# A change to a kernel

A Trainium2 kernel in Tile. Each change is traced through the code before it is run; then its result is given, and at the end why.

## The inputs

From the reference program:

~~~python
D_MODEL = 1024
BATCH = 1
SEQ = 256
DEPTH = 2
DIFF_QK_DIM = 64
DIFF_V_DIM = 2 * DIFF_QK_DIM
N_DIFF_HEADS = (D_MODEL // 2) // DIFF_V_DIM
DIFF_WIDTH = N_DIFF_HEADS * DIFF_V_DIM
SG_GROUP_DIM = 128
N_SG_GROUPS = (D_MODEL // 2) // SG_GROUP_DIM
SG_WIDTH = N_SG_GROUPS * SG_GROUP_DIM
MIX_WIDTH = DIFF_WIDTH + SG_WIDTH
CHUNK = 128
QK_COLS = N_DIFF_HEADS * 2 * DIFF_QK_DIM
IN_COLS = 2 * QK_COLS + DIFF_WIDTH + 2 * SG_WIDTH
ROPE_THETA = 10000.0
Q_BLOCK = 128
N_EXPERT_GROUPS = 4
EXPERTS_PER_GROUP = 8
N_EXPERTS = N_EXPERT_GROUPS * EXPERTS_PER_GROUP
TOP_K_IN_GROUP = 2
D_EXPERT = 512
DEEPNORM_ALPHA = (2.0 * DEPTH) ** 0.25
DEEPNORM_BETA = (8.0 * DEPTH) ** -0.25
LN_EPS = 1e-5
ADA_SCALE = 0.1
kernel_name = "hymba_diffattn_sgmlp_hmoe_deepnorm"
~~~

The reference program's inputs, by name, type and shape:

~~~text
x: float32 [1, 256, 1024]
c: float32 [1, 1024]
w_ada: float32 [2, 1024, 6144]
b_ada: float32 [2, 6144]
w_in: float32 [2, 1024, 2560]
lambda_q1: float32 [2, 64]
lambda_k1: float32 [2, 64]
lambda_q2: float32 [2, 64]
lambda_k2: float32 [2, 64]
subln_g: float32 [2, 128]
sg_ln_g: float32 [2, 4, 128]
sg_ln_b: float32 [2, 4, 128]
w_spatial: float32 [2, 4, 128, 128]
b_spatial: float32 [2, 4, 128]
w_out: float32 [2, 1024, 1024]
ln1_g: float32 [2, 1024]
ln1_b: float32 [2, 1024]
w_group: float32 [2, 1024, 4]
b_group: float32 [2, 4]
w_router: float32 [2, 4, 1024, 8]
b_router: float32 [2, 4, 8]
w_gate: float32 [2, 32, 1024, 512]
w_up: float32 [2, 32, 1024, 512]
w_down: float32 [2, 32, 512, 1024]
ln2_g: float32 [2, 1024]
ln2_b: float32 [2, 1024]
~~~

## The kernel

This version passes the check below. Parts that the changes do not touch are left out, as marked.

~~~python
import math
from contextlib import ExitStack
import concourse.bass as bass
import concourse.tile as tile
from concourse import mybir
from concourse._compat import with_exitstack
F32 = mybir.dt.float32
BF16 = mybir.dt.bfloat16
I32 = mybir.dt.int32
AF = mybir.ActivationFunctionType
ALU = mybir.AluOpType
AX = mybir.AxisListType
PSUM = bass.MemoryType.PSUM
P = 128
# ... lines 15 to 29 left out
):
    nc = tc.nc
    V, S, G, T = nc.vector, nc.scalar, nc.gpsimd, nc.tensor
    L = w_in.shape[0]
    D = x.shape[2]
    NT = x.shape[1]
    NTC = NT // P
    KD = D // P
    DE = w_gate.shape[3]
    KF = DE // P
    NE = w_gate.shape[1]
    NG = w_group.shape[2]
# ... lines 42 to 53 left out
    const = ctx.enter_context(tc.tile_pool(name="const", bufs=1))
# ... lines 55 to 59 left out
        def tile(shape, dt, tag, name):
            return small_pool.tile(shape, dt, tag=tag, name=name, bufs=2 if tag in TWO else 1)
    rows = ctx.enter_context(tc.tile_pool(name="rows", bufs=1))
    pa = ctx.enter_context(tc.tile_pool(name="pa", bufs=2, space=PSUM))
    py = ctx.enter_context(tc.tile_pool(name="py", bufs=4, space=PSUM))
    pm = ctx.enter_context(tc.tile_pool(name="pm", bufs=2, space=PSUM))
# ... lines 66 to 72 left out
    ADA_COLS = {"s1": (0, 2048), "g1": (2048, 3072), "s2": (3072, 5120), "g2": (5120, 6144)}
    def add_ada(l, part, ks):
        c0, c1 = ADA_COLS[part]
        n = 2048 // (c1 - c0)
        for k in ks:
            add(("ada", l, part, k), w_ada[l].rearrange("(p k) f -> p k f", k=KD)[:, n * k:n * k + n, c0:c1])
    def add_in(l, secs, halves=(0, 1)):
        for s in secs:
            w = w_in[l][:, s * 512:(s + 1) * 512]
            w = w.rearrange("(p k) f -> p k f", k=KD) if l else w.rearrange("(k p) f -> p k f", k=KD)
            for hf in halves:
                add(("in", l, s, hf), w[:, 4 * hf:4 * hf + 4, :])
# ... lines 85 to 102 left out
    def add_experts(l):
# ... lines 104 to 110 left out
        for i, unit in enumerate(UNITS):
            for nm, w in (("gate", w_gate), ("up", w_up)):
                for part in in_parts(i):
                    for place, _, _ in unit:
                        add((nm, l, place, part), of(w, place, KD, part))
            for part in down_parts(i):
                for place, _, _ in unit:
                    add(("down", l, place, part), of(w_down, place, KF, *part))
    Q_, K_, V_, U_, VS_ = 0, 1, 2, 3, 4
    for l in range(L):
        if l == 0:
            for hf in (0, 1):
                add_first(hf)
# ... lines 124 to 131 stand in the diff
            add_ada(l + 1, "s1", range(4))
        add_in(l, [V_])
# ... lines 134 to 142 stand in the diff
    slots = [both[i // 2][:, i % 2 * 2048:i % 2 * 2048 + 2048] for i in range(RING)]
    free = list(range(RING))
    last = []
    def choose(whole):
        pairs = [i for i in free if i ^ 1 in free]
# ... lines 148 to 154 left out
    pos = {"issued": 0, "done": 0}
    later = []
    def pump(limit=RING):
        while pos["issued"] < len(stream) and pos["issued"] - pos["done"] < limit:
            key, src = stream[pos["issued"]]
# ... lines 160 to 178 left out
            v = both[got[0] // 2] if whole else slots[got[0]]
            if len(src.shape) == 4:
                v = v.rearrange("p (k s f) -> p k s f", s=src.shape[2], f=src.shape[3])
            else:
                v = v.rearrange("p (k f) -> p k f", f=src.shape[2])[:, 0:src.shape[1], :]
            for d, s_ in [(v[:, j], src[:, j]) for j in range(2)] if len(src.shape) == 4 else [(v, src)]:
# ... lines 185 to 193 stand in the diff
            free.extend(slot_of.pop(key))
            pos["done"] += 1
        pump()
    class Work:
        def __init__(self, name, sizes):
            self.stack, self.sizes, self.name = ExitStack(), sizes, name
            self.pool = self.stack.enter_context(tc.tile_pool(name=name, bufs=1))
        def tile(self, shape, dt, tag, name, bufs=None):
            return self.pool.tile(shape, dt, tag=tag, name=f"{name}_{self.name}", bufs=bufs or self.sizes.get(tag, 1))
# ... lines 203 to 208 left out
    X = const.tile([P, NTC, KD, P], F32, name="X")
    fp = front_pool(0)
    xin = fp.tile([P, NTC, D], F32, tag="hT", name="xin")
    def Xn(tci, half=None):
        v = X[:, tci] if half is None else X[:, tci, :, half * 64:(half + 1) * 64]
        return v.rearrange("t k p -> t p k")
    badac = const.tile([P, L, 6, KD], F32, name="badac")
    cos = const.tile([P, NTC, 32], F32, name="cos")
    sin = const.tile([P, NTC, 32], F32, name="sin")
    bad0 = fp.tile([2 * KD, P], F32, tag="zv", name="bad0")
    nc.sync.dma_start(bad0, b_ada[0, 0:2 * D].rearrange("(r p) -> r p", p=P))
# ... lines 220 to 226 stand in the diff
                    compare_op=ALU.not_equal, fill=1.0)
    identb = const.tile([P, P], BF16, name="identb")
    V.tensor_copy(identb, ident)
    minus = const.tile([P, P], BF16, name="minus")
    V.tensor_scalar_mul(minus, ident, -1.0)
# ... lines 232 to 248 left out
    def dma(dst, src):
        later.append((dst, src))
    lncol = const.tile([P, 4, L, KD], F32, name="lncol")
    assert L == 2
# ... lines 253 to 256 left out
    V.tensor_tensor(pick, ident[:, 0:32], ident[:, 64:96], op=ALU.add)
    V.tensor_tensor(pick3, pick, ident[:, 96:128], op=ALU.add)
    rws = const.tile([NROW, 1], F32, name="rws")
    G.memset(rws, ALPHA)
    for r in (R_LN2G + L - 1, R_LN2B + L - 1):
# ... lines 262 to 265 left out
    sublnc = const.tile([P, L], F32, name="sublnc")
    selg = const.tile([P, 2], F32, name="selg")
    selh = const.tile([P, 2], F32, name="selh")
    for i in range(2):
        V.tensor_tensor(selh[:, i:i + 1], ident[:, 32 * i:32 * i + 1], ident[:, 64 + 32 * i:65 + 32 * i], op=ALU.add)
    for i in range(2):
        V.tensor_tensor(selg[:, i:i + 1], ident[:, 64 * i:64 * i + 1], ident[:, 64 * i + 32:64 * i + 33], op=ALU.add)
    wrs = [const.tile([P, KD, NG + NE], F32, name=f"wr{l}") for l in range(L)]
    lam = const.tile([P, L], F32, name="lam")
# ... lines 275 to 277 left out
    def load_spatial(l, fp):
        wsp = fp.tile([P, 4, P], F32, tag="wT", name=f"wsp{l}")
        if l == 0:
            dma(wsp, w_spatial[l].rearrange("g t s -> t g s"))
# ... lines 282 to 284 left out
    def spatial_T(l, fp):
        wsp = stage.pop(("w", l))
        G.affine_select(wsp, wsp, pattern=[[0, 4], [-1, P]], base=0, channel_multiplier=1,
                        compare_op=ALU.is_ge, fill=0.0)
        ps = pm.tile([P, 4, P], F32, tag="m", name=f"wTps{l}")
        for g in range(4):
            T.transpose(ps[:, g, :], wsp[:, g, :], ident)
        S.copy(wsp, ps)
# ... lines 293 to 298 stand in the diff
        V.memset(rw, 0.0)
        dma(rw[R_LN1G:R_LN1G + L], ln1_g)
        dma(rw[R_LN1B:R_LN1B + L], ln1_b)
        dma(rw[R_LN2G:R_LN2G + L], ln2_g)
        dma(rw[R_LN2B:R_LN2B + L], ln2_b)
        dma(rw[R_ADA:R_ADA + 2 * L], b_ada.rearrange("l (h s d) -> (l h) s d", h=2, s=3)[:, 2, :])
        dma(rw[R_SG:R_SG + L, 0:512], sg_ln_g.rearrange("l g f -> l (g f)"))
        dma(rw[R_SG:R_SG + L, 512:1024], sg_ln_b.rearrange("l g f -> l (g f)"))
        dma(rw[R_BS:R_BS + 1], b_spatial.rearrange("(o l) g t -> o (l g t)", o=1))
        dma(sublnc, subln_g.rearrange("l (p o) -> p l o", o=1))
        rb = rw[R_RT:R_RT + 1, 0:L * (NG + NE)].rearrange("o (l n) -> o l n", l=L)
        dma(rb[:, :, 0:NG], b_group.rearrange("(o l) g -> o l g", o=1))
        dma(rb[:, :, NG:], b_router.rearrange("(o l) g e -> o l (g e)", o=1))
        gst = fp.tile([1, 2, 2, L * 64], F32, tag="gr", name="lamst")
        lst = [gst[:, i] for i in range(2)]
        for i, w in enumerate((lambda_q1, lambda_k1, lambda_q2, lambda_k2)):
            dma(lst[i // 2][:, i % 2, :], w.rearrange("(o l) f -> o (l f)", o=1))
        stage["lam"] = lst
        load_spatial(0, fp)
        for i, w in enumerate((ln1_g, ln1_b, ln2_g, ln2_b)):
            dma(lncol[:, i], w.rearrange("l (p k) -> p l k", k=KD))
        copies = []
        def reorder(l, rg, rr):
            G.tensor_copy(wrs[l][:, :, 0:NG], rg)
            G.tensor_copy(wrs[l][:, :, NG:].rearrange("p k (g e) -> p g k e", g=NG), rr)
        for l in range(L):
            st = fp.tile([P, 3 * P], F32, tag="aT", name=f"rst{l}")
            rg = st[:, 0:KD * NG].rearrange("p (k g) -> p k g", g=NG)
            dma(rg, w_group[l].rearrange("(p k) g -> p k g", k=KD))
            rr = st[:, P:P + KD * NE].rearrange("p (g k e) -> p g k e", g=NG, e=EG)
            dma(rr, w_router[l].rearrange("g (p k) e -> p g k e", k=KD))
            copies.append(lambda l=l, rg=rg, rr=rr: reorder(l, rg, rr))
        return copies
    def setup_compute():
        lst = stage.pop("lam")
        sm = const.tile([1, 2, L], F32, name="lamsm")
        for i in range(2):
            V.tensor_tensor(lst[i][:, 0, :], lst[i][:, 0, :], lst[i][:, 1, :], op=ALU.mult)
            V.tensor_reduce(sm[:, i, :], lst[i][:, 0, :].rearrange("o (l f) -> o l f", l=L), axis=AX.X, op=ALU.add)
        ex = const.tile([1, 2, L], F32, name="lamex")
        S.activation(ex, sm, AF.Exp)
        lr = const.tile([1, L], F32, name="lamrow")
        V.tensor_tensor(lr, ex[:, 1, :], ex[:, 0, :], op=ALU.subtract)
        for l in range(L):
            V.tensor_scalar_add(lr[:, l:l + 1], lr[:, l:l + 1], -lam_init(l))
        stage["lr"] = lr
    def setup_lambda():
        lr = stage.pop("lr")
        ps = pm.tile([P, 512], F32, tag="m", name="lamps")
        T.matmul(ps[:, 0:L], onec[0:1, :].to_broadcast([1, P]), lr, start=True, stop=True)
        V.tensor_copy(lam, ps[:, 0:L])
    def scale_rows(fp):
# ... lines 351 to 353 left out
        V.tensor_copy(four, ident[0:NROW, 0:32].unsqueeze(1).to_broadcast([NROW, 4, 32]))
# ... lines 355 to 374 left out
    S.preload_act_table_set(LNEXP)
    modc = const.tile([P, L, 4, KD], F32, name="modc")
    def ada_add(l, first, raw):
        src = 0 if first == 0 else 3
        V.tensor_tensor(modc[:, l, first:first + 2, :], raw, badac[:, l, src:src + 2, :], op=ALU.add)
    def ada_sum(l, part, folded, meanwhile=None):
        ps = pa.tile([P, 512], F32, tag="a", name=f"ada{l}_{part}")
        if folded:
            for j in range(4):
                T.matmul(ps[32 * j:32 * j + 32], onec.to_broadcast([P, 32]),
                         held["ada", l, part, 0][:, 0, j * 512:(j + 1) * 512], start=True, stop=folded == KD)
            done(("ada", l, part, 0))
        for k in range(folded, KD):
            for j in range(4):
                T.matmul(ps[32 * j:32 * j + 32], cs(k), held["ada", l, part, k][:, 0, j * 512:(j + 1) * 512],
                         start=(k == 0), stop=(k == KD - 1))
            done(("ada", l, part, k))
            if meanwhile:
                meanwhile(k)
        return ps
    def first_sum(cc, meanwhile=None):
        ps = pm.tile([P, 512], F32, tag="m", name=f"first{cc}")
# ... lines 397 to 406 left out
    def first_cols(cc, ps, pool, meanwhile=None):
        r = pool.tile([P, 512], F32, tag="t2", name=f"firstr{cc}")
        S.copy(r, ps)
        if meanwhile:
            meanwhile()
        tp = pm.tile([P, 512], F32, tag="m", name="firstT")[:, 0:8].rearrange("p (k s) -> p k s", s=2)
# ... lines 413 to 417 left out
    def ada_cols(l, first, ps, pool, tps=None):
        r = pool.tile([P, 512], F32, tag="t2", name=f"adar{l}_{first}")
        S.copy(r, ps)
        raw = small.tile([P, 2, KD], F32, tag="adaraw", name=f"adaraw{l}_{first}")
        for k0 in (0, 4):
            tp = (tps or pm).tile([64, 4, 2, 2, 32], F32, tag="s" if tps else "m", name="adaT")
            for k in range(4):
                T.transpose(tp[:, k].rearrange("p w h c -> p (w h c)"), r[:, k0 + k::KD], ident)
            for h in range(2):
                V.tensor_copy(raw[64 * h:64 * h + 64, :, k0:k0 + 4].rearrange("p w k -> p k w"),
                              tp[:, :, :, h, 0])
# ... lines 429 to 435 stand in the diff
                if k == 0:
                    yield V.tensor_scalar_mul(acc[:, c], w[:, c], csl[:, k:k + 1])
                else:
                    yield V.scalar_tensor_tensor(acc[:, c], w[:, c], csl[:, k:k + 1], acc[:, c],
                                                 op0=ALU.mult, op1=ALU.add)
            if k:
                done(("ada", l, part, k))
    def gate_sum(l, part, which, ps=None):
        if ps is None:
            ps = pa.tile([P, 512], F32, tag="a", name=f"gate{l}_{part}")
            for i in range(2):
                spread(ps[64 * i:64 * i + 32], R_ADA + 2 * l + which // 3, i * 512, 512, True, False)
            ks = range(0, KD // 2, 2)
        else:
            ks = range(KD // 2, KD, 2)
        for k in ks:
            w = held["ada", l, part, k // 2]
            for i in range(2):
                for j in range(2):
                    p0 = 64 * i + 32 * j
                    T.matmul(ps[p0:p0 + 32], cs(k + j), w[:, j, i * 512:(i + 1) * 512],
                             start=(k == 0 and j == 1), stop=(k == KD - 2))
            done(("ada", l, part, k // 2))
        return ps
    def gate_copy(l, which, ps, pool, tag="t2"):
        r = pool.tile([P, 512], F32, tag=tag, name=f"gr{l}_{which}")
        S.copy(r, ps)
        return r
    def gate_finish(full, r):
        for h in range(2):
            ps2 = pm.tile([P, 512], F32, tag="m", name="gtps")
            T.matmul(ps2, selg[:, h:h + 1].to_broadcast([P, P]), r, start=True, stop=True)
            S.activation(full[:, h * 512:(h + 1) * 512], ps2, AF.Identity, bias=onec)
    def rescale_step(h, r, op):
        ps = pm.tile([P, 512], F32, tag="m", name="rsps")
        spread(ps, r, h * 512, 512, True, True)
        for tci in range(NTC):
# ... lines 473 to 477 left out
    def affine_cols(l, sub):
        gc = small.tile([P, KD], F32, tag=f"gc{sub}", name=f"gc{l}_{sub}")
        bc = small.tile([P, KD], F32, tag=f"bc{sub}", name=f"bc{l}_{sub}")
        sh, sc = modc[:, l, 2 * sub, :], modc[:, l, 2 * sub + 1, :]
        V.tensor_scalar_add(gc, sc, 1.0)
        g, b = (lncol[:, 0, l], lncol[:, 1, l]) if sub else (lncol[:, 2, l - 1], lncol[:, 3, l - 1])
        V.tensor_tensor(bc, b, gc, op=ALU.mult)
        V.tensor_tensor(bc, bc, sh, op=ALU.add)
        V.tensor_tensor(gc, gc, g, op=ALU.mult)
        return gc, bc
    def rstd_of(dst, v, scale, shape, nm, meanwhile=None):
        ve = small.tile(shape, F32, tag="rs_v" + nm, name="rsv")
        V.tensor_scalar(ve, v, scale, EPS, op0=ALU.mult, op1=ALU.add)
        y = small.tile(shape, F32, tag="rs_y" + nm, name="rsy")
        S.activation(y, ve, AF.Ln)
        S.activation(y, y, AF.Exp, scale=-0.5)
# ... lines 494 to 505 left out
        V.tensor_tensor(dst, y, t, op=ALU.mult)
# ... lines 507 to 512 left out
    def normalise(tci):
        st = small.tile([P, 2, 6], F32, tag="bnst", name="bnst")
        flat = X[:, tci].rearrange("t k p -> t (k p)")
        for h in range(2):
            V.bn_stats(st[:, h, :], flat[:, h * 512:(h + 1) * 512])
        mu, rs = mean_rstd(st)
        V.tensor_scalar(flat, flat, mu, rs, op0=ALU.subtract, op1=ALU.mult)
    def normalise_psum(tci, ps, st):
        mu, rs = mean_rstd(st)
        nm = small.tile([P, 1], F32, tag="nm", name="nm")
        V.scalar_tensor_tensor(nm, mu, -1.0, rs, op0=ALU.mult, op1=ALU.mult)
        S.activation(Xn(tci, 1), ps[1].rearrange("t (p k) -> t p k", k=KD), AF.Identity, scale=rs, bias=nm)
        V.tensor_scalar(Xn(tci, 0), ps[0].rearrange("t (p k) -> t p k", k=KD), mu, rs,
                        op0=ALU.subtract, op1=ALU.mult)
    def transpose_X(pool, tag, tci, kk):
        ps = pool.tile([P, 4, P], F32, tag=tag, name="hTps")
        for k in range(4):
            T.transpose(ps[:, k, :], X[:, tci, kk + k, :], ident)
        return ps
    def make_hT(dst_k, gc, bc, tci, early=None, both=True):
        for kk in range(0, KD, 4):
            ps = early.pop((tci, kk)) if early else transpose_X(pm, "m", tci, kk)
            for i in range(4):
                k = kk + i
                dst = dst_k(k)[:, tci * P:(tci + 1) * P]
                if kk == 0 and both:
                    V.tensor_scalar(dst, ps[:, i, :], gc[:, k:k + 1], bc[:, k:k + 1], op0=ALU.mult, op1=ALU.add)
                else:
                    S.activation(dst, ps[:, i, :], AF.Identity, scale=gc[:, k:k + 1], bias=bc[:, k:k + 1])
    def mixing(l, fp, y_prev, sts):
        hT = fp.tile([P, KD, NT], F32, tag="hT", name="hT")
        def section(l, s, tci):
            ps = pa.tile([P, 512], F32, tag="a", name=f"sec{l}_{s}_{tci}")
            for k in range(KD):
                T.matmul(ps, hT[:, k, tci * P:(tci + 1) * P], held["in", l, s, k // 4][:, k % 4, :],
# ... lines 548 to 551 left out
        def half_section(s, tci, hf, ps):
            for k in range(4 * hf, 4 * hf + 4):
                T.matmul(ps, hT[:, k, tci * P:(tci + 1) * P], held["in", 0, s, hf][:, k % 4, :],
# ... lines 555 to 557 left out
        def half_hT(hf):
            for tci in range(NTC):
                ps = early.pop((tci, 4 * hf))
                for i in range(4):
                    k = 4 * hf + i
                    dst, sh, sc = hT[:, k, tci * P:(tci + 1) * P], modc[:, 0, 0, k:k + 1], modc[:, 0, 1, k:k + 1]
                    if i % 2:
                        S.activation(dst, ps[:, i, :], AF.Identity, scale=sc, bias=sh)
                    else:
                        V.tensor_scalar(dst, ps[:, i, :], sc, sh, op0=ALU.mult, op1=ALU.add)
        if l > 0:
            gc, bc = affine.pop(l)
# ... lines 570 to 580 stand in the diff
                     for s, pool, tag in ((Q_, pa, "a"), (K_, py, "s")) for tci in range(NTC)]
            (_, _, q0), (_, _, q1), (_, _, k0), (_, _, k1) = tiles
            for s, tci, ps in tiles[:3]:
                half_section(s, tci, 0, ps)
            fsum = first_sum(1)
            def rest_of_k1():
                half_section(K_, 1, 0, k1)
            first_cols(1, fsum, fp, rest_of_k1)
            half_hT(1)
            half_section(Q_, 0, 1, q0)
            for tci in range(NTC):
                G.tensor_scalar_mul(X[:, tci], X[:, tci], ALPHA)
        qk = fp.tile([P, 2, H, NT], F32, tag="qk", name="qk")
        rq = {}
        def rope(ps, which, tci):
# ... lines 596 to 604 left out
            V.tensor_tensor(a[:, :, 0, :], a[:, :, 0, :], b[:, :, 0, :], op=ALU.subtract)
            V.tensor_tensor(a[:, :, 1, :], a[:, :, 1, :], b[:, :, 1, :], op=ALU.add)
            rq[which, tci] = a.rearrange("t m h f -> t (m h f)")
        def qk_T(which, tci):
            a = rq.pop((which, tci))
            ps = pm.tile([P, H, P], F32, tag="m", name="qkTps")
            for h in range(H):
                T.transpose(ps[:, h, :], a[:, h * P:(h + 1) * P], ident)
            S.copy(qk[:, which, :, tci * P:(tci + 1) * P], ps)
        zv = fp.tile([P, NTC, 512], F32, tag="zv", name="zv")
        def vs_part(tci):
            ps = section(l, VS_, tci)
            S.activation(zv[:, tci, :], ps, AF.Gelu)
        def vs_stats():
            mv = small.tile([P, NTC, 4, 2], F32, tag="sgmv", name="sgmv")
            for tci in range(NTC):
                for g in range(4):
                    st = small.tile([P, 6], F32, tag="sgst", name="sgst")
                    V.bn_stats(st, zv[:, tci, g * P:(g + 1) * P])
                    V.bn_aggr(mv[:, tci, g, :], st)
# ... lines 625 to 628 left out
        def vs_norm(mv, rs):
            for tci in range(NTC):
                for g in range(4):
                    z = zv[:, tci, g * P:(g + 1) * P]
                    V.tensor_scalar(z, z, mv[:, tci, g, 0:1], rs[:, tci, g:g + 1], op0=ALU.subtract, op1=ALU.mult)
            for c0, op in ((0, ALU.mult), (512, ALU.add)):
                ps = pm.tile([P, 512], F32, tag="m", name="sgps")
# ... lines 636 to 640 left out
        def scores(h):
            s_ps = [py.tile([P, 512], F32, tag="s", name=f"s{h}_{m}") for m in range(2)]
            for qc in range(2):
# ... lines 644 to 647 left out
                for m in range(2):
                    T.matmul(s_ps[m][:, c1 - P:c1], identb, maskb, start=False, stop=True,
                             skip_group_check=True)
# ... lines 651 to 730 left out
        def fold_on(n):
            for _ in range(n):
                next(folds, None)
        if l == 0:
# ... lines 735 to 740 left out
            half_section(K_, 1, 1, k1)
            qk_T(0, 1)
            rope(k0, 1, 0)
        else:
            q1 = section(l, Q_, 1)
# ... lines 746 to 748 left out
            fold_on(6)
            k0 = section(l, K_, 0)
            qk_T(0, 1)
            rope(k0, 1, 0)
            fold_on(7)
            k1 = section(l, K_, 1)
        qk_T(1, 0)
        rope(k1, 1, 1)
        fold_on(8)
# ... lines 758 to 762 left out
        fold_on(8)
        S.preload_act_table_set(LNEXP)
        mv, rs = vs_stats()
        zu = fp.tile([P, 4, NT], F32, tag="zu", name="zu")
        folds_too = ada_fold(l + 1, "s1") if l + 1 < L else iter(())
# ... lines 768 to 780 left out
        fold_on(12)
# ... lines 782 to 784 left out
        S.preload_act_table_set(LNEXP)
# ... lines 786 to 789 left out
        scores(1)
        vv = fp.tile([P, NTC, 512], F32, tag="zv", name="vv")
        S.copy(vv[:, 0, :], section(l, V_, 0))
        a_T(0)
        scores(2)
# ... lines 795 to 800 stand in the diff
        gt1 = cg[:, 1, :]
        att(0)
        att(1)
        if l + 1 < L:
            gr1 = gate_copy(l, 2, gate_sum(l, "g1", 2, gate_sum(l, "g1", 2)), fp, "gr")
# ... lines 806 to 812 left out
        def wo(tci, h, hf):
            w = held["out", l, h, hf]
            if hf == 1:
                o_ps[tci].append(py.tile([P, 512], F32, tag="s", name=f"wo{tci}{h}"))
            for kk in range(4):
                T.matmul(o_ps[tci][h], (cat, zu)[hf][:, kk, tci * P:(tci + 1) * P], w[:, kk, :],
                         start=(hf == 1 and kk == 0), stop=(hf == 0 and kk == 3))
            if tci == NTC - 1:
                done(("out", l, h, hf))
# ... lines 822 to 848 stand in the diff
        xv = Xn(tci, h)
        V.tensor_tensor(xv, xv, t.rearrange("t (p k) -> t p k", k=KD), op=ALU.add)
    def one_hot_max(lg, shape, nm, res):
        red = shape[:-1] + [1]
        n = shape[-1]
# ... lines 854 to 860 left out
        yield V.tensor_reduce(m, lg, axis=AX.X, op=ALU.max)
        yield V.tensor_tensor(oh, lg, m.to_broadcast(shape), op=ALU.is_equal)
        yield V.tensor_tensor(oh, oh, d.to_broadcast(shape), op=ALU.mult)
        yield V.tensor_reduce(f, oh, axis=AX.X, op=ALU.max)
        yield V.tensor_tensor(oh, oh, f.to_broadcast(shape), op=ALU.is_equal)
    def routing(l, wr, fp):
        Xp = fp.tile([P, KD, 3 * NTC * P // 2], F32, tag="Xp", name="Xp")
        parts = Xp.bitcast(BF16).rearrange("t k (a c d) -> t a c k d", a=3, c=NTC)
        left = {}
        def part(a, tci):
            if a == 0:
                S.copy(parts[:, 0, tci], X[:, tci])
# ... lines 873 to 887 stand in the diff
        NL = NG + NE
        ps2 = pa.tile([P, 512], F32, tag="a", name="rt2")
        lgp = ps2[:, 0:NTC * NL].rearrange("p (c n) -> p c n", c=NTC)
        def logits(tci):
            spread(lgp[:, tci], R_RT, l * NL, NL, True, False)
            for k in range(KD):
                T.matmul(lgp[:, tci], hk(k)[:, tci * P:(tci + 1) * P], wr[:, k, :], start=False, stop=(k == KD - 1))
# ... lines 895 to 932 stand in the diff
        le2 = lgbig[:, :, NL:NL + NE].rearrange("p c (g e) -> p c g e", g=NG)
        rg, ra, rb = [], [], []
        both = lgbig[:, :, NL + NE:].rearrange("p c (g e) -> p c g e", g=NG)
        ge = small.tile(sh3, F32, tag="ge", name="ge")
        def experts_of_groups():
# ... lines 938 to 940 left out
            yield V.tensor_tensor(both, ra[1], rb[1], op=ALU.add)
        def group():
            yield from one_hot_max(gl, sh3, "g", rg)
            yield V.tensor_tensor(ge, gl, rg[0].to_broadcast(sh3), op=ALU.subtract)
        g1 = group()
        for _ in experts_of_groups():
            next(g1, None)
        goh = rg[1]
        S.activation(ge, ge, AF.Exp)
        mk = small.tile(sh4, BF16, tag="mk", name="mk")
        V.tensor_tensor(mk, both, goh.unsqueeze(3).to_broadcast(sh4), op=ALU.mult)
# ... lines 952 to 960 left out
        posm = small.tile([P, NTC, NE], F32, tag="posm", name="posm")
        V.scalar_tensor_tensor(posm, mkf, -OFF, pos_ps, op0=ALU.mult, op1=ALU.add)
        def rest(pool):
            dv = small.tile([P, NTC, NG], F32, tag="dv", name="dv")
            V.tensor_tensor(dv, rb[0].rearrange("p c g o -> p c (g o)"), ra[0].rearrange("p c g o -> p c (g o)"),
                            op=ALU.subtract)
            S.activation(dv, dv, AF.Exp)
            gp = small.tile([P, NTC, 1], F32, tag="gp", name="gp")
            V.tensor_reduce(gp, ge, axis=AX.X, op=ALU.add)
# ... lines 970 to 984 left out
        def places(comb, pc, pool, done_):
# ... lines 986 to 991 left out
            yield V.tensor_reduce(rr, one, axis=AX.X, op=ALU.add)
# ... lines 993 to 999 left out
            for i, (src, dst) in enumerate(((kr, key), (iota[:, FIXED:NE], rank))):
                V.tensor_tensor(prod[0:1], one[0:1], src[0:1].unsqueeze(1).to_broadcast([1, NR, NR]), op=ALU.mult)
                V.tensor_reduce(dst[0:1, FIXED:], prod[0:1], axis=AX.X, op=ALU.add)
                yield V.tensor_scalar_add(kt[:, i, :], dst[0:1, FIXED:], OFF)
            keys[l] = kt
            V.tensor_tensor(pc[:, 0:NTC + 1, :], pc[:, 0:NTC + 1, :],
                            more.unsqueeze(1).to_broadcast([P, NTC + 1, NE]), op=ALU.subtract)
# ... lines 1007 to 1009 left out
            V.tensor_reduce(cm, pc[:, NTC, :], axis=AX.X, op=ALU.max)
# ... lines 1011 to 1013 left out
            done_["over"] = ovc, ci
            for nm, src in (("pos", posm), ("comb", comb)):
                for tci in range(NTC):
                    yield V.tensor_tensor(prod, one, src[:, tci, FIXED:].unsqueeze(1).to_broadcast(sh), op=ALU.mult)
# ... lines 1018 to 1024 stand in the diff
        wu = mp.tile([P, KD, P], F32, tag="XT", name="ovu", bufs=3)
        wd = [mp.tile([P, 512], F32, tag=tag, name=f"ovd_{tag}", bufs=1) for tag in ("a", "aT")]
        aT = mp.tile([P, NT], F32, tag="sg", name="ova", bufs=1)
        t = mp.tile([P, 512], F32, tag="t2", name="ovt")
        gps, ups = [pa.tile([P, 512], F32, tag="a", name=f"ovp{i}") for i in range(2)]
        ps = pm.tile([P, 512], F32, tag="m", name="ovps")
        with tc.If(n > SLOTS):
            parts = Xp.bitcast(BF16).rearrange("t k (a c d) -> t a c k d", a=3, c=NTC)
            for k in range(KD):
                for tci in range(NTC):
                    for a in range(3):
                        T.matmul(ps[:, tci * P:(tci + 1) * P], parts[:, a, tci, k, :], identb,
                                 start=(a == 0), stop=(a == 2))
                S.activation(Xp[:, k, 0:NT], ps[:, 0:NT], AF.Identity, scale=gc[:, k:k + 1], bias=bc[:, k:k + 1])
            with tc.For_i(0, NE, 1) as e:
                for kk in range(KF):
                    f0 = kk * P
# ... lines 1042 to 1048 left out
                    for pp, w in ((gps, wg), (ups, wu)):
                        for k in range(KD):
                            T.matmul(pp[:, 0:NT], w[:, k, :], Xp[:, k, 0:NT], start=(k == 0), stop=(k == KD - 1))
                    S.activation(aT, gps[:, 0:NT], AF.Silu)
# ... lines 1053 to 1060 left out
    def last_rows(l, mp):
        fg = mp.tile([P, D], F32, tag="XT", name="fing", bufs=3)
        fb = mp.tile([P, D], F32, tag="Xp", name="finb")
        for row, r in ((fg, R_LN2G + l), (fb, R_LN2B + l)):
            for h in range(2):
                ps = pm.tile([P, 512], F32, tag="m", name="finps")
# ... lines 1067 to 1073 stand in the diff
            g = mp.tile([P, NTC, 2 * P], BF16, tag="G", name=f"G{q}")
            for u, unit in enumerate(UNITS[2 * q:2 * q + 2]):
                (p0, _, w), n = unit[0], len(unit)
                sh = [P, NTC, n, w]
                V.tensor_tensor(g[:, :, u * P:(u + 1) * P].rearrange("p c (e s) -> p c e s", s=w),
                                iota[:, 0:w].unsqueeze(1).unsqueeze(1).to_broadcast(sh),
                                posm[:, :, p0:p0 + n].unsqueeze(3).to_broadcast(sh), op=ALU.is_equal)
            Gs[q] = g
        def weights(q):
            t = mp.tile([P, NTC, 2 * P], F32, tag="W", name=f"W{q}")
# ... lines 1084 to 1091 left out
        def gather(q, js=(0, 1)):
            g = Gs[q]
            nj = len(js)
            for j in js:
                XTs[2 * q + j] = mp.tile([P, KD, P], F32, tag="XT", name=f"XT{2 * q + j}", bufs=3)
            for kk in range(0, KD, 2):
                ps = pm.tile([P, 2, 2, P], F32, tag="m", name="gps")[:, :, 0:nj, :]
                for k in (kk, kk + 1):
                    for a in range(3):
                        for tci in range(NTC):
                            T.matmul(ps[:, k - kk].rearrange("p j s -> p (j s)"), parts[:, a, tci, k, :],
                                     g[:, tci, js[0] * P:(js[-1] + 1) * P], start=(a == 0 and tci == 0), stop=(a == 2 and tci == NTC - 1))
                for k in (kk, kk + 1):
                    for i, j in enumerate(js):
                        dst = XTs[2 * q + j][:, k, :]
                        if kk % 4 == 0:
                            V.tensor_scalar(dst, ps[:, k - kk, i, :], gc[:, k:k + 1], bc[:, k:k + 1],
                                            op0=ALU.mult, op1=ALU.add)
                        else:
                            S.activation(dst, ps[:, k - kk, i, :], AF.Identity,
                                         scale=gc[:, k:k + 1], bias=bc[:, k:k + 1])
        y = [[py.tile([P, 512], F32, tag="s", name=f"y{tci}{h}") for h in range(2)] for tci in range(NTC)]
        wts, eos, fin = {}, {}, None
        st = small.tile([P, NTC, 2, 6], F32, tag="bnst2", name="bnst2")
        def proj(i, nm):
            xt = XTs[i]
            ps = pa.tile([P, 512], F32, tag="a", name=f"{nm}{i}")
            for k in range(KD):
                part = next(q for q in in_parts(i) if q[0] <= k < q[1])
                for place, c0, w in UNITS[i]:
                    T.matmul(ps[c0:c0 + w], xt[:, k, c0:c0 + w],
                             held[nm, l, place, part][:, k - part[0], :], start=(k == 0), stop=(k == KD - 1))
                if k == part[1] - 1:
                    done(*[(nm, l, place, part) for place, _, _ in UNITS[i]])
            return ps
        def scatter(i, tci, hs=(0, 1)):
            wt, eo = wts[i], eos[i]
            for h in hs:
                T.matmul(y[tci][h], wt[:, tci, :], eo[:, h, :],
                         start=(i == 0), stop=(i == NU - 1))
        def add_x():
            for tci in range(NTC):
                for h in range(2):
                    T.matmul(y[tci][h], ident, Xn(tci, h), start=False, stop=False)
        def w_T(i):
            w = Ws[i // 2]
            ps = pm.tile([P, NTC, P], F32, tag="m", name="wtps")
            for tci in range(NTC):
                T.transpose(ps[:, tci, :], w[:, tci, (i % 2) * P:(i % 2 + 1) * P], ident)
            t = mp.tile([P, NTC, P], F32, tag="wt", name=f"wt{i}", bufs=1)
            S.copy(t, ps)
# ... lines 1143 to 1151 stand in the diff
        placed = {}
        sort = places(comb, pc, mp, placed)
        def sort_on(until):
            while until not in placed and next(sort, None) is not None:
                pass
        sort_on("over")
        for i in range(NU):
            gps = proj(i, "gate")
            sg = mp.tile([P, 512], F32, tag="sg", name=f"sg{i}", bufs=1)
            S.activation(sg, gps, AF.Silu)
# ... lines 1162 to 1169 left out
            a = mp.tile([P, 512], F32, tag="a", name=f"act{i}", bufs=1)
            V.tensor_tensor(a, sg, ups, op=ALU.mult)
            if i == 0:
                gate_finish(gt2, gr)
                gather(0, (1,))
            if i % 2 == 0 and i // 2 + 1 < NQ:
                if i == 0:
                    sort_on("pos")
# ... lines 1178 to 1180 left out
            ps = pm.tile([P, KF, P], F32, tag="m", name="atps")
            for kk in range(KF):
                T.transpose(ps[:, kk, :], a[:, kk::KF], ident)
            aT = mp.tile([P, KF, P], F32, tag="aT", name=f"eaT{i}", bufs=1)
# ... lines 1185 to 1195 left out
            eo = mp.tile([P, 2, 512], F32, tag="eo", name=f"eo{i}", bufs=1)
            eos[i] = eo
            dps = [pm.tile([P, 512], F32, tag="m", name="dps") for h in range(2)]
            for part in down_parts(i):
                ks, cs_ = part
                for kk in range(*ks):
                    for h in range(cs_[0] // 512, cs_[1] // 512):
                        c0 = h * 512 - cs_[0]
                        for place, s0, w in UNITS[i]:
                            T.matmul(dps[h][s0:s0 + w], aT[:, kk, s0:s0 + w],
                                     held["down", l, place, part][:, kk - ks[0], c0:c0 + 512],
                                     start=(kk == 0), stop=(kk == KF - 1))
                done(*[("down", l, place, part) for place, _, _ in UNITS[i]])
# ... lines 1209 to 1211 left out
                if last and part == ((0, 2), (512, 1024)):
                    for tci in range(NTC):
                        scatter(i, tci, (0,))
                    for tci in range(NTC):
                        V.bn_stats(st[:, tci, 0, :], y[tci][0])
            if i == NU - 3:
                rescale(R_LN1G + l, R_LN1B + l)
            if i == NU - 2:
                spill(l, gc, bc, Xp, *placed["over"], gt2, mp)
                add_x()
                if l + 1 == L:
                    fin = last_rows(l, mp)
                if l + 1 < L:
                    affine[l + 1] = affine_cols(l + 1, 0)
# ... lines 1226 to 1232 stand in the diff
    early, affine = {}, {}
    for l in range(L):
        if l == 0:
            copies = setup_loads(fp)
            pump()
            for f in copies:
                f()
            def x_in():
                for tci in range(NTC):
                    (V.tensor_copy if tci else S.copy)(X[:, tci], xin[:, tci].rearrange("t (p k) -> t k p", k=KD))
            bad0T = const.tile([P, 2, KD], F32, name="bad0T")
            def first_X(m):
                if m == 1:
                    ps = pm.tile([P, 512], F32, tag="m", name="badT")
                    T.transpose(ps[:, 0:2 * KD], bad0, ident[0:2 * KD, 0:2 * KD])
                    V.tensor_copy(bad0T.rearrange("p s k -> p (s k)"), ps[:, 0:2 * KD])
                    x_in()
                elif m == 2:
                    for kk in (0, 4):
                        for tci in range(NTC):
                            ps = py.tile([P, 4, P], F32, tag="s", name="hTps")
                            for k in range(4):
                                T.transpose(ps[:, k, :], xin[:, tci, (kk + k) * P:(kk + k + 1) * P], ident)
                            early[tci, kk] = ps
            first_cols(0, first_sum(0, first_X), fp)
            del xin
        else:
            fp = front_pool(l)
            load_spatial(l, fp)
# ... lines 1262 to 1269 stand in the diff
            for tci in range(NTC):
                V.bn_aggr(mv[:, tci, :], sts[tci])
            rs = small.tile([P, NTC], F32, tag="frs", name="frs")
            os = [mp.tile([P, D], F32, tag="XT", name=f"o{tci}", bufs=3) for tci in range(NTC)]
            pieces = [(tci, h, slice(h * 512, (h + 1) * 512)) for tci in range(NTC) for h in range(2)]
            def centre():
                for tci, h, cs in pieces:
                    yield V.scalar_tensor_tensor(os[tci][:, cs], y[tci][h], mv[:, tci, 0:1], fg[:, cs],
                                                 op0=ALU.subtract, op1=ALU.mult)
            centred = centre()
            rstd_of(rs, mv[:, :, 1], 1.0, [P, NTC], "fin", centred)
            for _ in centred:
                pass
            for tci, h, cs in pieces:
                o = os[tci][:, cs]
                V.scalar_tensor_tensor(o, o, rs[:, tci:tci + 1], fb[:, cs], op0=ALU.mult, op1=ALU.add)
                (nc.sync if h else S).dma_start(out[0, tci * P:(tci + 1) * P, cs], o)
        mp.stack.close()
_INS = ['x', 'c', 'w_ada', 'b_ada', 'w_in', 'lambda_q1', 'lambda_k1', 'lambda_q2', 'lambda_k2', 'subln_g',
# ... lines 1289 to 1320 left out
~~~

## The check

Each version is built for the chip and then run in the instruction-level simulator with its race detector on. The run must end, and the outputs must be finite and agree with the reference within bounds. A version can fail by a data race, a semaphore race, a deadlock, NaN or inf, wrong values, a read of memory that it has not written, or a refusal by the build. The simulator fills memory that was never written with NaN and refuses most reads of bytes that still belong to an earlier tile. Tile gives a tile its slot at its first write; tiles of one tag take their slots in the order in which the code first writes them, while other ready work may be reordered; a deadlock over slots is found when the kernel is built.

## Change 1, to the kernel above

~~~diff
--- before.py
+++ after.py
@@ -124,8 +124,10 @@
                 add_in(l, [Q_, K_], (hf,))
             add_in(l, [VS_])
         if l > 0:
-            add_ada(l, "g1", range(4))
-            add_in(l, [Q_, K_, VS_])
+            add_ada(l, "g1", range(2))
+            add_in(l, [Q_])
+            add_ada(l, "g1", range(2, 4))
+            add_in(l, [K_, VS_])
         add_ada(l, "s2", range(4 if l == 0 else 8))
         add_in(l, [U_])
         if l + 1 < L:
@@ -134,9 +136,8 @@
         if l + 1 < L:
             add_ada(l, "g1", range(4))
             add_ada(l + 1, "s1", range(4, 8))
+            add_ada(l, "s2", range(4, 8))
         add_out(l)
-        if l == 0:
-            add_ada(l, "s2", range(4, 8))
         add_ada(l, "g2", range(4))
         add_experts(l)
     both = [ring.tile([P, 8 * 512], F32, tag=f"w{i}", name=f"w{i}") for i in range(RING // 2)]
@@ -185,9 +186,10 @@
                 nc.sync.dma_start(d, s_, **cond)
             held[key] = v
             pos["issued"] += 1
-            for d, s_ in later[:3]:
-                nc.sync.dma_start(d, s_)
-            del later[:3]
+            if pos["issued"] >= 12:
+                for d, s_ in later[:3]:
+                    nc.sync.dma_start(d, s_)
+                del later[:3]
     def done(*keys):
         for key in keys:
             held.pop(key)
@@ -220,7 +222,6 @@
     pump(4)
     for tci in range(NTC):
         nc.sync.dma_start(xin[:, tci, :], x[0, tci * P:(tci + 1) * P, :])
-    nc.sync.dma_start(badac, b_ada.rearrange("l (s p k) -> p l s k", s=6, k=KD))
     ident = const.tile([P, P], F32, name="ident")
     G.memset(ident, 0.0)
     G.affine_select(ident, ident, pattern=[[-1, P]], base=0, channel_multiplier=1,
@@ -293,6 +294,7 @@
         return wsp
     def setup_loads(fp):
         dma(cos, rope_cos.rearrange("(c p) f -> p c f", p=P))
+        dma(badac, b_ada.rearrange("l (s p k) -> p l s k", s=6, k=KD))
         dma(sin, rope_sin.rearrange("(c p) f -> p c f", p=P))
         rw = fp.tile([NROW, D], F32, tag="zu", name="rw")
         stage["rw"] = rw
@@ -429,7 +431,7 @@
         ada_add(l, first, raw)
     def ada_fold(l, part):
         acc = held["ada", l, part, 0][:, 0, :]
-        for k in range(4 if (l, part) == (0, "s2") else KD):
+        for k in range(KD):
             w = held["ada", l, part, k][:, 0, :]
             for j in range(4):
                 c = slice(j * 512, (j + 1) * 512)
@@ -570,11 +572,12 @@
             gsum1 = gate_sum(l, "g1", 2)
             normalise_psum(0, y_prev[0], sts[0])
             make_hT(lambda k: hT[:, k], gc, bc, 0, early)
-            gate_sum(l, "g1", 2, gsum1)
+            V.bn_stats(sts[1][:, 1, :], y_prev[1][1])
             normalise_psum(1, y_prev[1], sts[1])
             q0 = section(l, Q_, 0)
+            make_hT(lambda k: hT[:, k], gc, bc, 1, early)
+            gate_sum(l, "g1", 2, gsum1)
             gr1 = gate_copy(l, 2, gsum1, fp, "gr")
-            make_hT(lambda k: hT[:, k], gc, bc, 1, early)
         else:
             half_hT(0)
             tiles = [(s, tci, pool.tile([P, 512], F32, tag=tag, name=f"sec0_{s}_{tci}"))
@@ -795,6 +798,8 @@
         a_T(1)
         scores(3)
         S.copy(vv[:, 1, :], section(l, V_, 1))
+        if l == 0:
+            fold_on(6)
         ovs = [py.tile([P, 512], F32, tag="s", name=f"att{qc}").rearrange("t (h d) -> t h d", h=H) for qc in range(NTC)]
         cg = fp.tile([P, 2, D], F32, tag="hT", name="cg")
         cat = cg[:, 0, :].rearrange("p (h t) -> p h t", h=H)
@@ -822,27 +827,30 @@
         ats = [att_norm(ovs[tci], tci) for tci in range(NTC)]
         ovs.clear()
         fold_too(6)
-        asum2 = None
         for tci in range(NTC):
             for h in range(2):
                 wo(tci, h, 1)
-            if l > 0 and tci == 0:
-                asum2 = ada_sum(l, "s2", KD)
-            elif l > 0:
-                ada_cols(l, 2, asum2, fp)
             att_T(tci, ats[tci])
             fold_too(8 if tci == 0 else 0)
+            fold_on(0 if tci == 0 else 6)
         ats.clear()
-        asum = None
+        asum = asum2 = None
         for tci in range(NTC):
             for h in range(2):
                 if tci == 0 and h == 0 and l + 1 < L:
                     asum = ada_sum(l + 1, "s1", 8)
                 elif tci == 0 and h == 1 and l + 1 < L:
                     ada_cols(l + 1, 0, asum, fp)
+                elif tci == 1 and h == 0:
+                    asum2 = ada_sum(l, "s2", KD)
+                elif tci == 1 and h == 1:
+                    ada_cols(l, 2, asum2, fp)
                 wo(tci, h, 0)
                 residual(tci, h, o_ps[tci][h], gt1, fp)
-            normalise(tci)
+                if tci == 0 and h == 0:
+                    fold_on(4)
+            if tci == 0:
+                normalise(0)
     def residual(tci, h, ps, gt, pool):
         t = pool.tile([P, 512], F32, tag="t2", name="res")
         V.tensor_tensor(t, ps, gt[:, h * 512:(h + 1) * 512], op=ALU.mult)
@@ -873,15 +881,15 @@
                 return
             for h in range(2):
                 k = slice(4 * h, 4 * h + 4)
-                S.copy(parts[:, a, tci, k], left[tci][h].rearrange("t (k d) -> t k d", k=4))
-        def subtract(a, tci):
-            if a == 0:
-                left[tci] = [py.tile([P, 512], F32, tag="s", name=f"left{tci}{h}") for h in range(2)]
-            for h in range(2):
+                S.copy(parts[:, a, tci, k], left[tci, h].rearrange("t (k d) -> t k d", k=4))
+        def subtract(a, tci, hs=(0, 1)):
+            for h in hs:
                 k = slice(4 * h, 4 * h + 4)
                 if a == 0:
-                    T.matmul(left[tci][h], ident, X[:, tci, k, :], start=True, stop=False)
-                T.matmul(left[tci][h], minus, parts[:, a, tci, k], start=False, stop=True, skip_group_check=(a > 0))
+                    pool, tag = ((py, "s"), (pm, "m"))[tci]
+                    left[tci, h] = pool.tile([P, 512], F32, tag=tag, name=f"left{tci}{h}")
+                    T.matmul(left[tci, h], ident, X[:, tci, k, :], start=True, stop=False)
+                T.matmul(left[tci, h], minus, parts[:, a, tci, k], start=False, stop=True, skip_group_check=(a > 0))
         hTs = [fp.tile([P, KD // 2, NT], F32, tag="XT", name=f"hT{i}") for i in range(2)]
         def hk(k):
             return hTs[k // 4][:, k % 4]
@@ -895,38 +903,29 @@
         for kk in (0, 4):
             early[0, kk] = transpose_X(pm, "m", 0, kk)
         part(0, 0)
-        if l == 0:
-            asum2 = ada_sum(l, "s2", KD // 2)
-            ada_cols(l, 2, asum2, fp, py)
-            gc, bc = affine_cols(l, 1)
-            subtract(0, 0)
-            make_hT(hk, gc, bc, 0, early)
-            part(1, 0)
-        else:
-            gc, bc = affine_cols(l, 1)
-            make_hT(hk, gc, bc, 0, early, both=False)
-            subtract(0, 0)
-            gsum = gate_sum(l, "g2", 5)
-            part(1, 0)
+        gc, bc = affine_cols(l, 1)
+        make_hT(hk, gc, bc, 0, early, both=False)
+        gsum = gate_sum(l, "g2", 5)
+        subtract(0, 0)
+        normalise(1)
         for kk in (0, 4):
-            early[1, kk] = transpose_X(pm, "m", 1, kk)
+            early[1, kk] = transpose_X(py, "s", 1, kk)
         make_hT(hk, gc, bc, 1, early)
         part(0, 1)
+        part(1, 0)
         logits(0)
-        subtract(1, 0)
         logits(1)
         lgbig = fp.tile([P, NTC, NL + 2 * NE], F32, tag="wt", name="lgbig")
         lg = lgbig[:, :, 0:NL]
         V.tensor_copy(lg, lgp)
         subtract(0, 1)
+        subtract(1, 0)
+        part(1, 1)
         part(2, 0)
-        part(1, 1)
-        if l == 0:
-            gsum = gate_sum(l, "g2", 5)
-        else:
-            gate_sum(l, "g2", 5, gsum)
+        gate_sum(l, "g2", 5, gsum)
         subtract(1, 1)
         part(2, 1)
+        gr = gate_copy(l, 5, gsum, fp)
         gl = lg[:, :, 0:NG]
         sh3, sh4 = [P, NTC, NG], [P, NTC, NG, EG]
         le = lg[:, :, NG:].rearrange("p c (g e) -> p c g e", g=NG)
@@ -1018,7 +1017,7 @@
                     yield V.tensor_reduce(src[:, tci, FIXED:], prod, axis=AX.X, op=ALU.add)
                 done_[nm] = True
         hTs.clear()
-        return gc, bc, Xp, posm, rest, places, gsum
+        return gc, bc, Xp, posm, rest, places, gr
     def spill(l, gc, bc, Xp, ovc, ci, gt, mp):
         n = nc.values_load(ci[0:1, 0:1], min_val=0, max_val=NT + 32)
         wg = Xp[:, :, NT:NT + P]
@@ -1067,7 +1066,7 @@
                 spread(ps, r, h * 512, 512, True, True)
                 (V.tensor_copy if h else S.copy)(row[:, h * 512:(h + 1) * 512], ps)
         return fg, fb
-    def experts(l, gc, bc, Xp, posm, rest, places, gsum, mp):
+    def experts(l, gc, bc, Xp, posm, rest, places, gr, mp):
         Gs, Ws, XTs = {}, {}, {}
         parts = Xp.bitcast(BF16).rearrange("t k (a c d) -> t a c k d", a=3, c=NTC)
         def selection(q):
@@ -1143,9 +1142,6 @@
             wts[i] = t
         selection(0)
         gather(0, (0,))
-        if l == 0:
-            gate_sum(l, "g2", 5, gsum)
-        gr = gate_copy(l, 5, gsum, mp)
         comb, pc = rest(mp)
         gt2 = rows.tile([P, D], F32, tag="row", name=f"gt{l}")
         weights(0)
@@ -1226,7 +1222,8 @@
         S.preload_act_table_set(LNEXP)
         for tci in range(NTC):
             scatter(NU - 1, tci, (1,))
-            V.bn_stats(st[:, tci, 1, :], y[tci][1])
+            if tci == 0 or l + 1 == L:
+                V.bn_stats(st[:, tci, 1, :], y[tci][1])
         sts = [st[:, tci] for tci in range(NTC)]
         return y, sts, fin
     y, sts = None, None
@@ -1262,8 +1259,8 @@
         mixing(l, fp, y, sts)
         fp.stack.close()
         mp = moe_pool(l)
-        gc, bc, Xp, posm, rest, places, gsum = routing(l, wrs[l], mp)
-        y, sts, fin = experts(l, gc, bc, Xp, posm, rest, places, gsum, mp)
+        gc, bc, Xp, posm, rest, places, gr = routing(l, wrs[l], mp)
+        y, sts, fin = experts(l, gc, bc, Xp, posm, rest, places, gr, mp)
         if l + 1 == L:
             fg, fb = fin
             mv = small.tile([P, NTC, 2], F32, tag="fmv", name="fmv")
~~~

### Trace

1. The diff in order.
 - Stream, `l > 0`: g1 is split around Q.
 - Stream, `l == 0`: s2 keys 4..7 move in front of `add_out(l)`.
 - `pump`: side DMAs from `later` go out only once `pos["issued"] >= 12`.
 - `badac` load: moved from a direct DMA into `later`, second in the list.
 - `ada_fold`: 8 keys for every part, so layer 0's s2 is folded whole.
 - Layer 1 opening: the `bn_stats` of `y_prev[1][1]` arrives here; the second `gate_sum` moves after `q0`; `make_hT` for chunk 1 moves in front of it and of `gr1`.
 - Mixing: extra `fold_on(6)`, `fold_on(0/6)`, `fold_on(4)`; `asum2` moves among the second-half `wo` calls; `normalise(1)` leaves.
 - Routing: `left` is keyed `(tci, h)`, chunk 1 in pm "m"; `early[1, kk]` goes to py "s"; one order for both layers; `gr` is made here.
 - Experts and call sites: `gsum` becomes `gr`; the last `bn_stats` is skipped for `tci == 1` in layer 0.

2. Stream split for layer 1. `gate_sum(l, "g1", 2)` pops keys 0 and 1 (`range(0, KD // 2, 2)`). `section(l, Q_, 0)` reads Q. The second `gate_sum` pops keys 2 and 3. The new order matches that use; `q1` reads Q again later, which only holds Q's slots longer. No g1 or Q key is read before its place in the stream.

3. Does layer 0's fold read s2 keys 4..7 before they are issued? If `add_first` adds four items per half, which its unprinted body does not confirm, the order is: first and Q/K 1–12, VS 13–14, s2 15–18, U 19–20, s1 21–24, V 25–26, g1 27–30, s1 31–34, s2 keys 4..7 35–38. The printed shared calls are `fold_on(8)`, `fold_on(8)`, `fold_on(12)`, so key 4 is first read on call 17. By then 12 first and Q/K items, two VS items and s2 keys 1..3 are done, U not counted: 17 done. Item 35 then needs RING of at least 18. The RING value and the U lines are left out.

4. Is the fold finished before `ada_sum(l, "s2", KD)`? It yields 8 × 4 = 32 times, and a 33rd `next` runs the last `done`. Layer 0 gets at least 28 + 6 + 6 + 4 = 44 calls before `asum2`. With `folded == KD` the matmul has `start=True, stop=True`, the k loop is empty, and key 0 is released by `done(("ada", l, part, 0))`. Layer 1 has 6 + 7 + 8 + 8 + 12 = 41 earlier calls, so the moved sum is complete there too.

5. `later`. The printed `dma` calls are: cos, badac, sin (3); eight into `rw`; `sublnc` (1); `rb` (2); lambda (4); `wsp` (1); `lncol` (4); routers (4). The sum is 27, or nine groups of three. Then `pump()` runs and `for f in copies: f()` reads the router staging tiles, which are last in the list. Are they written by then? Nothing is done yet, so `pump` stops at RING issues. Groups leave at issues 12 to 20, so issue 20 sends entries 25–27. The copies are covered if RING is at least 20. A smaller ring would leave `rg` or `rr` unwritten when read. RING's line is left out and a full space sum cannot be formed. The first four `pump(4)` issues precede the list in either version, so the old code needed only RING 13 and does not settle it. This stays open.

6. `badac`: its reader is `ada_add`, first printed on layer 0's s2 path at the end of mixing. Layer 0's first columns have `bad0T`. Many issues lie between, so the second entry is written long before.

7. Layer 1 opening. pa has two slots: `gsum1`, then `q0`. The next pa tile, `q1`, comes after `gr1` has copied `gsum1`. `gsum1`'s open accumulation is in its own bank, so Q's start flag does not clear its bits; the Trainium skill's PSUM page limits that clearing to one bank and the written quadrants. `sts[1][:, 1, :]` is written before `normalise_psum(1, ...)` reads both halves, and half 0 was written at the end of the experts.

8. Mixing tail. `asum` and `asum2` take pa one after the other, each copied by `ada_cols`, whose transposes use pm. The four `o_ps` fill py and need no fifth slot. `normalise(0)` follows both chunk 0 residuals.

9. Routing slots. pm: two `early[0, kk]`, released by `make_hT(..., 0, ...)`. py: `left[0, 0]`, `left[0, 1]`, then two `early[1, kk]`: exactly four, the `o_ps` having been read by the residuals. pm then serves `left[1, 0]` and `left[1, 1]`, held to `part(2, 1)`; no printed pm tile lies between. pa: `gsum` and `rt2`, the latter read by `V.tensor_copy(lg, lgp)`, the former by `gate_copy`. No cycle follows.

10. Routing values. `normalise(1)` precedes `transpose_X(py, "s", 1, kk)` and `part(0, 1)`. Per chunk the order is part 0, subtract 0, part 1, subtract 1, part 2: chunk 0's `subtract(1, 0)` comes after `part(1, 0)`, and chunk 1's after `part(1, 1)`. Each residue has its own bank, so `start=True` in another cannot disturb it. `make_hT` finds both early tiles, popping one per `kk`. PSUM is read only by ScalarE and VectorE.

11. `gr` now sits in mp tag "t2" from routing to `gate_finish(gt2, gr)`. The printed "t2" users in between are none; `ovt` in `spill` comes later. g2 keys 2 and 3 follow keys 0 and 1 in the stream. `proj`'s pa tiles find `gsum` already copied.

12. Weighing: the slot orders, fold counts and residue sequences close on printed lines. The riskiest access is the read of the router staging tiles in `copies`. The line that must close it is `if pos["issued"] >= 12:` with 27 entries sent by issue 20; it holds for a ring of 20 or more, and would be an unwritten read otherwise. No printed line shows a shorter ring, so the forecast is a pass, with that read as the main doubt.

Verdict before the run: it passes the check (chance of passing: 64 in 100).

### Result

The version read memory that it had not written, or went out of bounds.

~~~text
RuntimeError: Attempt to read data for sbuf tensor rst0_front0_169 (id: 47) accessed memory that's uninitialized
~~~

## Trying a fix

Step 5 found it: `rst0_front0_169` is `st` of `rst0`, list entries 24 and 25, which leave at issue 19 or later. The ring likely stops sooner. A repair must send every entry before `copies` run, for any ring size; draining `later` there keeps the threshold.

~~~diff
--- before.py
+++ after.py
@@ -1233,4 +1233,6 @@
             copies = setup_loads(fp)
             pump()
+            while later:
+                nc.sync.dma_start(*later.pop(0))
             for f in copies:
                 f()
~~~

After `pump()` fills the ring, the loop sends what is left of the 27 entries, so both router stagings and every other setup tile are written before any reader, and in list order. Weight loads keep their lead of at least twelve issues. The message came from the run, so the build had already accepted keys and slots. The remaining risk is a value or race fault in the reordered routing or mixing that the first stop hid; the traced orders speak against one. Chance of passing: 86 in 100.

The patched version passed the check.

The run confirms that draining `later` before the copies removes the unwritten read, without a chip run. The patch cures the fault for any ring size. The try called a short ring only "likely"; the sum of space below settles that it holds fewer than 20 slots. It gives up the spread of three side loads per stream issue: what remains leaves in one burst, ahead of the next weight loads. The try's "must send every entry" asked too much: `copies` read only the four router entries, which stood last in the queue. Queueing them first in `setup_loads` would be another repair, untried.

## Why change 1 failed

A queued load exists for its reader only once its `dma_start` is written into the program: Tile can order a reader only after writes already traced. The rule comes from the code and the message. Before the change there was no threshold, and 26 entries left in nine groups by issue 13. On a chip `wrs` would take whatever lay in the staging tile, with no later copy in the printed lines; this was not run.

The trace in hindsight. Step 5 found the exact read and the issue that decides, 20, then stopped at "a full space sum cannot be formed". That a ring of 20 is needed follows from the printed limit in `pump`; that it would be enough, "covered if RING is at least 20", also rests on lines 160 to 178, which are left out and where the slots are chosen. Step 12 turned that into a pass with "No printed line shows a shorter ring". A lower bound on the space was enough.

Each slot is 2048 F32, 8 KiB, so 20 slots take 160 KiB. `X` takes 8 KiB and the `rows` tile `gt2` 4 KiB. The expert pool's printed tags take at least 40 KiB: XT 12, Xp 12, eo 4, W, sg, a, aT and t2 2 each, G and wt 1 each. That makes 212 KiB, while the Trainium skill's SBUF page gives about 208 KiB usable per partition.

So a ring of 20 could not fit and the read had to fail. The 13 that Step 5 derived for the old code was correctly counted, but it is only a minimum. The fold calls of steps 3 and 4, such as 44 and 41, and the slot and residue orders of steps 8 to 10 agree with the patched version's pass.

Step 6 named the wrong first reader of `badac`: in layer 0 `ada_cols(l + 1, 0, asum, fp)` ends in `ada_add` and is written before `ada_cols(l, 2, asum2, fp)`. Both come late in mixing, so its conclusion stands.

To carry over. When a change delays queued loads, count the issue at which the last one leaves and compare it with the ring's limit at the first reader. If the ring's size is not shown, bound it from above by summing the tiles that must share SBUF with it.
